# A change to a kernel

A Trainium2 kernel in Tile. Each change is traced through the code before it is run; then its result is given, and at the end why.

## The inputs

From the reference program:

~~~python
D_MODEL = 2048
BATCH = 1
SEQ = 512
DEPTH = 1
N_META = 16
BLOCK_Q = 128
SB_HEADS = 8
SB_HEAD_DIM = 128
SB_WIDTH = SB_HEADS * SB_HEAD_DIM
DIFF_HEADS = 8
DIFF_QK_DIM = 64
DIFF_V_DIM = 2 * DIFF_QK_DIM
DIFF_QK_WIDTH = DIFF_HEADS * 2 * DIFF_QK_DIM
DIFF_WIDTH = DIFF_HEADS * DIFF_V_DIM
MIX_WIDTH = SB_WIDTH + DIFF_WIDTH
IN_SIZES = (SB_WIDTH, SB_WIDTH, SB_WIDTH, SB_WIDTH,
            DIFF_QK_WIDTH, DIFF_QK_WIDTH, DIFF_WIDTH, DIFF_WIDTH)
IN_WIDTH = 4 * SB_WIDTH + 2 * DIFF_QK_WIDTH + 2 * DIFF_WIDTH
ROPE_THETA = 500000.0
ROT_DIM = DIFF_QK_DIM // 4
RMS_EPS = 1e-6
SUBLN_EPS = 1e-5
kernel_name = "hybrid_stickbreak_diffattn_layer"
_drawn_inputs = setup_inputs
def setup_inputs(seed: int = 0) -> dict:
    key = jax.random.key(seed)
    ks = jax.random.split(key, 13)
    f32 = jnp.float32
    x = jax.random.normal(ks[0], (BATCH, SEQ, D_MODEL), f32)
    meta = jax.random.normal(ks[1], (N_META, D_MODEL), f32)
    norm_w = 1.0 + 0.02 * jax.random.normal(ks[2], (DEPTH, D_MODEL), f32)
    w_in = jax.random.normal(ks[3], (DEPTH, D_MODEL, IN_WIDTH), f32) * D_MODEL ** -0.5
    q_norm_w = 1.0 + 0.02 * jax.random.normal(ks[4], (DEPTH, DIFF_QK_DIM), f32)
    k_norm_w = 1.0 + 0.02 * jax.random.normal(ks[5], (DEPTH, DIFF_QK_DIM), f32)
    lambda_q1 = 0.1 * jax.random.normal(ks[6], (DEPTH, DIFF_QK_DIM), f32)
    lambda_k1 = 0.1 * jax.random.normal(ks[7], (DEPTH, DIFF_QK_DIM), f32)
    lambda_q2 = 0.1 * jax.random.normal(ks[8], (DEPTH, DIFF_QK_DIM), f32)
    lambda_k2 = 0.1 * jax.random.normal(ks[9], (DEPTH, DIFF_QK_DIM), f32)
    subln_w = 1.0 + 0.02 * jax.random.normal(ks[10], (DEPTH, DIFF_V_DIM), f32)
    w_out = jax.random.normal(ks[11], (DEPTH, MIX_WIDTH, D_MODEL), f32) * MIX_WIDTH ** -0.5
    return {"x": x, "meta": meta, "norm_w": norm_w, "w_in": w_in,
            "q_norm_w": q_norm_w, "k_norm_w": k_norm_w,
            "lambda_q1": lambda_q1, "lambda_k1": lambda_k1,
            "lambda_q2": lambda_q2, "lambda_k2": lambda_k2,
            "subln_w": subln_w, "w_out": w_out}
def setup_inputs(seed=0):
    import zlib
    import numpy as np
    out = dict(_drawn_inputs(seed))
    spreads = {}
    factors = {'norm_w': 3.761,
     'q_norm_w': 8.0,
     'k_norm_w': 8.0,
     'lambda_q1': 6.971,
     'lambda_k2': 8.0,
     'subln_w': 22.897}
    for name, (base, spread) in spreads.items():
        noise = np.random.default_rng([zlib.crc32(name.encode()), seed]).standard_normal(out[name].shape)
        drawn = base * np.exp(spread * noise) if base else spread * noise
        out[name] = __import__('jax').numpy.asarray(drawn.astype(out[name].dtype))
    for name, factor in factors.items():
        out[name] = (out[name] * factor).astype(out[name].dtype)
    return out
~~~

## The kernel

This version passes the check below. Parts that the changes do not touch are left out, as marked.

~~~python
import math
from contextlib import ExitStack
import numpy as np
import concourse.bacc as bacc
import concourse.bass as bass
import concourse.tile as tile
from concourse import mybir
from concourse.bass_utils import run_bass_kernel_spmd
F32 = mybir.dt.float32
F32R = mybir.dt.float32r
BF16 = mybir.dt.bfloat16
AF = mybir.ActivationFunctionType
ALU = mybir.AluOpType
AX = mybir.AxisListType
P = 128
META = 16
SEQ = 512
T = META + SEQ
QH = SEQ // 2
MH = META // 2
TH = QH + MH
KT = 16
NH = 8
NB = SEQ // P
NKB = 5
UK = 4
F = 8
NS = F // (2 * UK)
NSTD = (KT - F) // UK
EPS = 1e-6
SUB_EPS = 1e-5
NEG = -1.0e30
SB_SCALE = 1.0 / math.sqrt(128.0)
DF_SCALE = 1.0 / 8.0
LAM_INIT = 0.8 - 0.6 * math.exp(-0.3 * 0)
C_ID, C_MSB, C_MDF, C_BLK, C_ONE = 0, 128, 256, 384, 512
C_COS = 640
C_SIN = C_COS + T
C_COL = C_SIN + T
C_N = C_COL + 8
M_NW, M_QW, M_KW, M_SW, M_LAM = 0, 16, 17, 18, 19
M_N = 19 + 256
SHUF = [(j + 8) if j < 8 else (j - 8) if j < 16 else j for j in range(32)]
B11, B21, B22, T1, T2, T3, T4 = range(7)
def pairs():
    o = []
    for h in range(NH):
        o += [("d_kv", h, 40 + h, 48 + h), ("d_qg", h, 32 + h, 56 + h)]
        o += [("s_kv", h, 8 + h, 16 + h), ("s_qg", h, h, 24 + h)]
    return o
def mix_order():
    return [e for h in range(NH) for e in (8 + h, h)]
def units():
    u = [(0, F + UK * n) for n in range(NSTD)]
    for e in range(2):
        for half in range(2):
            u += [(e, half * (F // 2) + UK * j) for j in range(NS)]
    u += [(1, F + UK * n) for n in range(NSTD)]
    return u
NU = len(units())
GRP = 2
def build(nc, tc, ctx, hT, win, wout, xres, prm, cst, out):
    V, S, G, PE = nc.vector, nc.scalar, nc.gpsimd, nc.tensor
    hp = tc.high_priority
    cp = ctx.enter_context(tc.tile_pool(name="cp", bufs=1))
    up = ctx.enter_context(tc.tile_pool(name="up", bufs=1))
    wp = ctx.enter_context(tc.tile_pool(name="wp", bufs=1))
    ap_ = ctx.enter_context(tc.tile_pool(name="ap", bufs=1))
    ww = ctx.enter_context(tc.tile_pool(name="ww", bufs=1))
    sp = ctx.enter_context(tc.tile_pool(name="sp", bufs=1))
    pp = ctx.enter_context(tc.tile_pool(name="pp", bufs=2, space=bass.MemoryType.PSUM))
    dp = ctx.enter_context(tc.tile_pool(name="dp", bufs=1, space=bass.MemoryType.DRAM))
    def ps_at(name):
        return pp.tile([P, 1024], F32, tag="at", name=name)
    def ps_pj(name):
        return pp.tile([P, 512], F32, tag="pj", name=name, bufs=4)
    def st_tile(name):
        return ww.tile([P, T], F32, tag="st", name=name, bufs=5)
    def w1_tile(name, dt=F32):
        return ww.tile([P, T], dt, tag="w1", name=name, bufs=2)
    def w2_tile(name, dt=F32):
        return ww.tile([P, T], dt, tag="w2", name=name, bufs=1)
    def w3_tile(name, dt=F32):
        return ww.tile([P, T], dt, tag="w3", name=name, bufs=1)
    half = lambda t: t.rearrange("p (c n) -> p c n", c=2)
    def place(t, c, q):
        return [(t[:, META + c * QH:META + (c + 1) * QH], slice(0, QH))] + (
            [] if q else [(t[:, c * MH:(c + 1) * MH], slice(QH, TH))])
    half_ps = lambda t: t.rearrange("p (c n) -> p c n", c=2)[:, :, :TH]
    def split(hi, lo, src):
        S.activation(hi, src, AF.Copy)
        V.tensor_tensor(lo, src, hi.bitcast(F32), op=ALU.subtract)
    nc.scalar.preload_act_table_set("natural_log_exp_and_others")
    pr = cp.tile([P, M_LAM], F32, name="pr")
    nc.scalar.dma_start(pr, prm[:, :M_LAM])
    plan = pairs()
    raw = {}
    wops = {}
    def w_load(s, g):
        t = wp.tile([P, GRP, UK, P], F32, tag="wr", name=f"wr{s}_{g}", bufs=4)
        nc.sync.dma_start(t, win[s, g])
        for j in range(GRP):
            raw[s, GRP * g + j] = t[:, j]
    def w_split(src, nm):
        hi = wp.tile([P, UK, P], F32R, tag="wh", name=nm + "_h", bufs=5)
        lo = wp.tile([P, UK, P], F32R, tag="wl", name=nm + "_l", bufs=5)
        split(hi, lo, src)
        return hi, lo
    def w_raw(s, which):
        if which == "e1":
            return [raw[s, n] for n in range(NSTD)]
        if which == "e2":
            return [raw[s, NU - NSTD + n] for n in range(NSTD)]
        q = ("a11", "a12", "a21", "a22").index(which)
        return [raw[s, NSTD + q * NS + j] for j in range(NS)]
    def w_prep(s, which):
        if s >= len(plan):
            return
        E = V if s == 0 else G
        nm = f"w{s}{which}"
        with hp(offset=600):
            if which == "s1":
                src = [wp.tile([P, UK, P], F32, tag="ws", name=f"ws{s}_{j}", bufs=NS) for j in range(NS)]
                for t, x, y in zip(src, w_raw(s, "a21"), w_raw(s, "a22")):
                    E.tensor_tensor(t, x, y, op=ALU.add)
                raw[s, "s"] = src
            elif which == "s2":
                src = raw[s, "s"]
                for t, x in zip(src, w_raw(s, "a11")):
                    E.tensor_tensor(t, t, x, op=ALU.subtract)
            elif which == "s4":
                src = w_raw(s, "a12")
                for t, x in zip(src, raw[s, "s"]):
                    E.tensor_tensor(t, t, x, op=ALU.subtract)
            elif which == "s3":
                src = w_raw(s, "a21")
                for t, x in zip(src, w_raw(s, "a11")):
                    E.tensor_tensor(t, x, t, op=ALU.subtract)
            else:
                src = w_raw(s, which)
            wops[s, which] = [w_split(x, f"{nm}{j}") for j, x in enumerate(src)]
    us = {}
    ut = []
    hts = {}
    ht_tags = [(ww, "st")] * 5 + [(ww, "w1")] * 2 + [(ap_, "ath"), (ap_, "atl")] * 2 + [
        (sp, "vh"), (sp, "vl"), (ww, "w2"), (ww, "w3"), (ww, "bc")]
    ht_bufs = {"st": 5, "w1": 2, "ath": 2, "atl": 2}
    def h_load(k):
        pool, tag = ht_tags.pop(0)
        hts[k] = pool.tile([P, T], F32, tag=tag, name=f"ht{k}", bufs=ht_bufs.get(tag, 1))
        nc.sync.dma_start(hts[k], hT[k])
        return hts[k]
    nw = lambda k: pr[:, M_NW + k:M_NW + k + 1]
    t = wp.tile([P, GRP, UK, P], F32, tag="wr", name="wr0_0", bufs=4)
    for j in range(GRP):
# ... lines 156 to 159 left out
    for k in range(F, KT):
# ... lines 161 to 163 left out
        hi = up.tile([P, T], F32R, tag=f"uh{k}", name=f"uh{k}")
        lo = up.tile([P, T], F32R, tag=f"ul{k}", name=f"ul{k}")
        S.activation(hi, ht, AF.Copy, scale=nw(k))
        V.scalar_tensor_tensor(lo, ht, nw(k), hi.bitcast(F32), op0=ALU.mult, op1=ALU.subtract)
        us[k] = (hi, lo)
    w_prep(0, "e2")
    for k in range(F // 2):
        if k == 2:
            w_load(0, 1)
        h1, h2 = h_load(k), h_load(k + F // 2)
        pool, tag = ((ap_, "a"), (sp, "dk"), (sp, "sk"))[k % 3]
        x = pool.tile([P, 8, TH], F32, tag=tag, name=f"x{k}")
        S.activation(x[:, 1::-1], half(h1), AF.Copy, scale=nw(k))
        V.tensor_scalar(x[:, 2:4], half(h2), nw(k + F // 2), None, op0=ALU.mult)
        V.tensor_tensor(x[:, 4], x[:, 0], x[:, 1], op=ALU.subtract)
        V.tensor_tensor(x[:, 6], x[:, 3], x[:, 0], op=ALU.subtract)
        V.tensor_tensor(x[:, 5], x[:, 3], x[:, 4], op=ALU.subtract)
        V.tensor_tensor(x[:, 7], x[:, 2], x[:, 5], op=ALU.subtract)
        hi = up.tile([P, 7, TH], F32R, tag=f"uth{k}", name=f"uth{k}")
        lo = up.tile([P, 7, TH], F32R, tag=f"utl{k}", name=f"utl{k}")
        S.activation(hi, x[:, 1:8], AF.Copy)
        (G if k == 2 else V).tensor_tensor(lo, x[:, 1:8], hi.bitcast(F32), op=ALU.subtract)
        ut.append((hi, lo))
    for g in range(2, NU // GRP - 1):
        w_load(0, g)
    ident = cp.tile([P, P], F32, name="ident")
    nc.sync.dma_start(ident, cst[:, C_ID:C_ID + P])
    cos_t = cp.tile([P, T], F32, name="cos_t")
    sin_t = cp.tile([P, T], F32, name="sin_t")
    cols = cp.tile([P, 8], F32, name="cols")
# ... lines 194 to 199 left out
    idb = cp.tile([P, P], BF16, name="idb")
    V.tensor_copy(idb, ident)
    msb = cp.tile([P, P], BF16, name="msb")
    V.tensor_copy(msb, stage[:, C_MSB - P:C_MSB])
    mdf = cp.tile([P, P], BF16, name="mdf")
    V.tensor_copy(mdf, stage[:, C_MDF - P:C_MDF])
    ones_in = cp.tile([P, P], F32R, name="ones_in")
    V.tensor_scalar(ones_in, stage[:, C_ONE - P:C_ONE], 1.0 / 16.0, None, op0=ALU.mult)
    ones_t = cp.tile([P, 1], F32, name="ones_t")
    V.memset(ones_t, 1.0)
    mhalf = cp.tile([P, 2 * NKB], F32, name="mhalf")
    V.memset(mhalf, -0.5)
    accs = []
    order = list(range(F, KT)) + [k + j for k in range(F // 2) for j in (0, F // 2)]
    for j, k in enumerate(order):
        E = V if j == 15 else G
        if j < 2:
            t = (ww, sp)[j].tile([P, T], F32, tag=("sh", "dq0")[j], name=f"acc{j}")
# ... lines 218 to 223 left out
    V.tensor_tensor(acc, acc, accs[1], op=ALU.add)
# ... lines 225 to 227 left out
    V.tensor_tensor(accl, acc, acch.bitcast(F32), op=ALU.subtract)
    rstd = cp.tile([P, T], F32, name="rstd")
# ... lines 230 to 232 left out
        cs = slice(c * TH, (c + 1) * TH)
# ... lines 234 to 238 left out
        for dst, sl in place(ms, c, False):
            V.tensor_scalar(dst, msv[:, c, sl], EPS, None, op0=ALU.add)
    S.activation(t, ms, AF.Ln)
    S.activation(rstd, t, AF.Exp, scale=-0.5)
    G.tensor_tensor(t, rstd, rstd, op=ALU.mult)
    V.tensor_tensor(t, ms, t, op=ALU.mult)
    V.tensor_scalar(t, t, -0.5, 1.5, op0=ALU.mult, op1=ALU.add)
    V.tensor_tensor(rstd, rstd, t, op=ALU.mult)
    rq = cp.tile([P, 4], F32, name="rq")
    rqs = cp.tile([P, 4], F32, name="rqs")
    nrqs = cp.tile([P, 4], F32, name="nrqs")
    rq2 = cp.tile([P, 4], F32, name="rq2")
    rk = cp.tile([P, NKB], F32, name="rk")
    rk2 = cp.tile([P, NKB], F32, name="rk2")
# ... lines 253 to 262 left out
    V.tensor_scalar(rqs, rq, SB_SCALE, None, op0=ALU.mult)
    V.tensor_scalar(nrqs, rq, -SB_SCALE, None, op0=ALU.mult)
    V.tensor_tensor(rq2, rq, rq, op=ALU.mult)
    V.tensor_tensor(rk2, rk, rk, op=ALU.mult)
    nlam = cp.tile([P, 1], F32, name="nlam")
# ... lines 268 to 271 left out
    ld = cp.tile([P, 2], F32, name="ld")
    le = cp.tile([P, 2], F32, name="le")
    V.tensor_tensor(lt, lv[:, :, 0, :], lv[:, :, 1, :], op=ALU.mult)
    V.tensor_reduce(ld, lt, axis=AX.X, op=ALU.add)
# ... lines 276 to 278 left out
    qw8 = cp.tile([P, 1], F32, name="qw8")
    V.tensor_scalar(qw8, pr[:, M_QW:M_QW + 1], DF_SCALE, None, op0=ALU.mult)
    kw = pr[:, M_KW:M_KW + 1]
    sw8 = cp.tile([P, 1], F32, name="sw8")
    V.tensor_scalar(sw8, pr[:, M_SW:M_SW + 1], 1.0 - LAM_INIT, None, op0=ALU.mult)
    def mm(o, w, u, start, stop, more=False):
        PE.matmul(o, w[0], u[0], start=start, stop=False, skip_group_check=more)
        PE.matmul(o, w[0], u[1], start=False, stop=False, skip_group_check=more)
        PE.matmul(o, w[1], u[0], start=False, stop=stop, skip_group_check=more)
    def product(o, ws, b, start, stop, more=False):
        n, m = NS * UK, o.shape[1]
        for k in range(n):
            w = [x[:, k % UK] for x in ws[k // UK]]
            u = [x[:, b, :m] for x in ut[k]]
            mm(o, w, u, start and k == 0, stop and k == n - 1, more)
    def plain(o, c, ws, start, stop, more=False, part=None):
        n, m = NSTD * UK, o.shape[1]
        for k in range(n) if part is None else range(part * UK, part * UK + UK):
            w = [x[:, k % UK] for x in ws[k // UK]]
            u = [x[:, c * TH:c * TH + m] for x in us[F + k]]
            mm(o, w, u, start and k == 0, stop and k == n - 1, more)
    def ev(name):
        return wp.tile([P, TH], F32, tag="ev", name=name, bufs=3)
    def proj_pair(s, res):
        o1, o2 = st_tile(f"o{s}a"), st_tile(f"o{s}b")
        res += [o1, o2]
        qonly = plan[s][0][2:] == "qg"
        n = QH if qonly else TH
        W = lambda which: wops[s, which]
        bank = lambda x: ps_pj(f"pj{s}{x}")[:, :n]
        def copied(n, o):
            t = ev(f"ev{s}_{n}")[:, :o.shape[1]]
            with hp(offset=600):
                S.activation(t, o, AF.Copy)
            return t
        def summed(o, c, x, y):
            with hp(offset=600):
                for dst, sl in place(o, c, qonly):
                    V.tensor_tensor(dst, x[:, sl], y[:, sl], op=ALU.add)
        if s == 0:
            b, e = bank("b"), bank("e")
            plain(b, 0, W("e1"), True, False)
            plain(e, 1, W("e1"), True, False)
            c, g = bank("c"), ps_at("pj0g")[:, :TH]
            plain(c, 0, W("e2"), True, False)
            plain(g, 1, W("e2"), True, True)
            g22 = w3_tile("g22")[:, :TH]
            S.activation(g22, g, AF.Copy)
            w_prep(s, "a11")
            w_prep(s, "s1")
            w_prep(s, "a12")
            w_prep(s, "s2")
        if s + 1 < len(plan):
            for g in range(NU // GRP):
                w_load(s + 1, g)
        a = bank("a")
        product(a, W("a11"), B11, True, True)
        m1 = copied(1, a)
        yield
        d = ps_at("pj0d")[:, :TH] if s == 0 else bank("d")
        w_prep(s, "s4")
        product(d, W("s1"), T1, True, True)
        m5 = copied(5, d)
        yield
        if s:
            b = bank("b")
            plain(b, 0, W("e1"), True, False)
            yield
            yield
        product(b, W("a12"), B21, False, True)
        summed(o1, 0, b, m1)
        w_prep(s, "s3")
        yield
        product(a, W("s2"), T2, False, True, True)
        u2 = copied(2, a)
        with hp(offset=600):
            G.tensor_tensor(m1, u2, m5, op=ALU.add)
        yield
        if s:
            e = bank("e")
            plain(e, 1, W("e1"), True, False)
            yield
            yield
        w_prep(s, "a22")
        product(e, W("s4"), B22, False, True)
        summed(o1, 1, e, m1)
        yield
        if s:
            w_prep(s, "e2")
        product(a, W("s3"), T3, False, True, True)
        u3 = copied(3, a)
        yield
        if s:
            c = bank("c")
        product(c, W("a22"), T4, s > 0, s == 0)
        w_prep(s + 1, "a11")
        yield
        if s:
            for j in range(NSTD):
                plain(c, 0, W("e2"), False, True, part=j)
                if j == NSTD - 1:
                    summed(o2, 0, c, u3)
                    w_prep(s + 1, "s1")
                yield
                plain(a, 1, W("e2"), False, True, True, part=j)
                if j < NSTD - 1:
                    yield
        else:
            summed(o2, 0, c, u3)
            w_prep(s + 1, "s1")
            with hp(offset=600):
                V.tensor_tensor(m5, m5, g22, op=ALU.add)
        w_prep(s + 1, "e1")
        summed(o2, 1, a, m5)
        yield
        w_prep(s + 1, "a12")
        w_prep(s + 1, "s2")
        yield
    at_off = [0, 256, 640, 1152]
    a_all = ap_.tile([P, 1792], F32, tag="a", name="a_all")
    G.memset(a_all, 0.0)
    a_t = [a_all[:, at_off[i]:at_off[i] + P * (i + 2)] for i in range(NB)]
    at4 = []
    for nm in ("h", "l"):
        t = ap_.tile([P, 256], F32R, tag="at4" + nm, name="at4" + nm)
        G.memset(t[:, 0:P].bitcast(F32), 0.0)
        at4.append(t)
    def v_tiles(raw_v, nm):
        G.tensor_tensor(raw_v, raw_v, rstd, op=ALU.mult)
        pt = ps_at(nm + "_pt")
        for b in range(NKB):
            m = min(P, T - b * P)
            PE.transpose(pt[:m, b * P:(b + 1) * P], raw_v[:, b * P:b * P + m], ident)
        vh = sp.tile([P, NKB, P], F32R, tag="vh", name=nm + "_vh")
        vl = sp.tile([P, NKB, P], F32R, tag="vl", name=nm + "_vl")
        pv = pt[:, :NKB * P].rearrange("p (b n) -> p b n", b=NKB)
        split(vh[:, :4], vl[:, :4], pv[:, :4])
        split(vh[:META, 4], vl[:META, 4], pv[:META, 4])
        return vh, vl
    def gate(g, nm):
        gf = g[:, META:]
        G.tensor_tensor(gf, gf, rstd[:, META:], op=ALU.mult)
        sg = w1_tile(nm + "_sg")[:, :SEQ]
        S.activation(sg, gf, AF.Sigmoid)
        G.tensor_tensor(gf, gf, sg, op=ALU.mult)
        return gf
    def s_views(ps, i):
        n = META + P * (i + 1)
        if n <= 512:
            return n, ps[:, :n], [(ps[:, :max(n, 256)], slice(0, max(n, 256)))], ps[:, n - P:n]
        v = half_ps(ps)
        return n, v, [(v[:, c], slice(c * TH, (c + 1) * TH)) for c in range(2)], v[:, 1, TH - P:]
    def sview(t, i):
        return t if i < 3 else half(t)
    def pv_product(vh, vl, nm, res):
        starts = [0, 112, 240, 256, 256]
        ops = []
        def turned(b):
            i0 = max(b - 1, 0)
            pt = ps_at(f"{nm}_at{b}")[:, :SEQ]
            kk = P if b < 4 else META
            for i in range(i0, NB):
                PE.transpose(pt[:kk, i * P:(i + 1) * P], a_t[i][:, b * P:b * P + kk], ident)
            if b < 4:
                h = ap_.tile([P, SEQ], F32R, tag="ath", name=f"{nm}_ah{b}", bufs=2)
                l = ap_.tile([P, SEQ], F32R, tag="atl", name=f"{nm}_al{b}", bufs=2)
                qs = slice(i0 * P, SEQ)
                split(h[:, qs], l[:, qs], pt[:, qs])
                h, l = h[:, starts[b]:], l[:, starts[b]:]
            else:
                h, l = at4
                split(h[:kk, P:], l[:kk, P:], pt[:kk, 3 * P:])
            ops.append((b, kk, h, l))
        turned(0)
        yield 1.3
        turned(1)
        yield 1.3
        po = ps_pj(nm + "_o")
        for n in range(NKB):
            b, kk, h, l = ops[n]
            qs = slice(starts[b], SEQ)
            for n_, (x, y) in enumerate(((vh, h), (vh, l), (vl, h))):
                PE.matmul(po[:, qs], x[:kk, b], y[:kk], start=(b == 0 and n_ == 0),
                          stop=(b == NKB - 1 and n_ == 2))
            if n + 2 < NKB:
                turned(n + 2)
            yield 1.3
        res.append(po)
    mixed_d = [dp.tile([P, SEQ], F32, tag=f"mix{e}", name=f"mixd{e}") for e in range(16)]
    def sb_keys(hd, rk_, kst):
        nm = f"sb{hd}"
        yield 0.5
        G.tensor_tensor(rk_, rk_, rstd, op=ALU.mult)
        sk = sp.tile([P, 4, T], F32R, tag="sk", name=nm + "_sk")
        split(sk[:, 0], sk[:, 1], rk_)
        kst.append(sk)
    def sb_head(hd, kst, rv, rq_, rg):
        nm = f"sb{hd}"
# ... lines 477 to 480 left out
        for i in range(NB):
# ... lines 482 to 498 left out
            yield 1.5 if i < 3 else 2.5
        vh, vl = v_tiles(rv, nm)
        yield 1
        gs = gate(rg, nm)
        res = []
        yield from pv_product(vh, vl, nm, res)
        po = res[0]
        V.tensor_tensor(gs, po, gs, op=ALU.mult)
        nc.sync.dma_start(mixed_d[hd], gs)
        yield 1
    lo_half, hi_half = slice(0, 64), slice(64, 128)
    halves = (lo_half, hi_half)
    def rope(x, ts, nm):
        n = ts.stop - ts.start
        sh = ww.tile([P, T], F32, tag="sh", name=nm + "_sh")[:, :n]
        V.stream_shuffle(sh, x, SHUF)
        G.tensor_tensor(sh, sh, sin_t[:, ts], op=ALU.mult)
        G.tensor_tensor(x, x, cos_t[:, ts], op=ALU.mult)
        V.tensor_tensor(x, x, sh, op=ALU.add)
    def small(nb, nm):
        return sp.tile([P, nb, 2], F32, tag="sm", name=nm, bufs=4)
    def rows_rsqrt(ms, nb, scale, scale2, eps, nm):
        bc = [P, nb, 2]
        m, r = small(nb, nm + "_m"), small(nb, nm + "_r")
        if scale2 is None:
            V.tensor_scalar(m, ms, eps, None, op0=ALU.add)
        else:
            V.tensor_tensor(m, ms, scale2.unsqueeze(2).to_broadcast(bc), op=ALU.mult)
            V.tensor_scalar(m, m, eps, None, op0=ALU.add)
        G.tensor_tensor(r, m, mhalf[:, :2 * nb].rearrange("p (a c) -> p a c", c=2), op=ALU.pow)
        if scale is not None:
            V.tensor_tensor(r, r, scale.unsqueeze(2).to_broadcast(bc), op=ALU.mult)
        return r
    def diff_q(hd, q, qst):
        nm = f"df{hd}"
# ... lines 534 to 536 left out
        S.activation(qf, qf, AF.Copy, scale=qw8)
# ... lines 538 to 543 left out
        for c in range(2):
            t = sp.tile([P, SEQ], F32R, tag=f"dq{c}", name=f"{nm}_qs{c}")
# ... lines 546 to 550 left out
    def diff_k(hd, k, kst):
        nm = f"df{hd}"
        ksq = w1_tile(nm + "_ksq")
        S.activation(ksq, k, AF.Square)
        S.activation(k, k, AF.Copy, scale=kw)
# ... lines 556 to 565 left out
        rd = dp.tile([2, T], F32, tag="rd", name=nm + "_rd", bufs=2)
# ... lines 567 to 569 left out
        bc = ww.tile([P, T], F32, tag="bc", name=nm + "_bc")
# ... lines 571 to 573 left out
        V.tensor_tensor(k, k, bc, op=ALU.mult)
        dk = sp.tile([P, 4, T], F32R, tag="dk", name=nm + "_dk")
# ... lines 576 to 584 left out
    def diff_head(hd, kst, rv, rq_, rg):
        nm = f"df{hd}"
# ... lines 587 to 589 left out
        for i in range(NB):
            qs = slice(i * P, (i + 1) * P)
            pts = []
            sums = sp.tile([P, 2], F32, tag="sums", name=f"{nm}_sum{i}", bufs=2)
            for c in range(2):
# ... lines 595 to 600 left out
                mxn = sp.tile([P, 1], F32, tag="mxn", name=f"{nm}_mx{i}{c}", bufs=4)
# ... lines 602 to 607 left out
            rec = sp.tile([P, 2], F32, tag="rec", name=f"{nm}_rec{i}", bufs=2)
            V.reciprocal(rec, sums)
            cf = sp.tile([P, 1], F32, tag="cf", name=f"{nm}_cf{i}", bufs=2)
# ... lines 611 to 614 left out
        vh, vl = v_tiles(rv, nm)
        yield 1
        gs = gate(rg, nm)
        res = []
        yield from pv_product(vh, vl, nm, res)
        po = res[0]
        osq = w1_tile(nm + "_osq")[:, :SEQ]
        S.activation(osq, po, AF.Square)
        V.tensor_tensor(gs, po, gs, op=ALU.mult)
# ... lines 624 to 628 left out
        rd = dp.tile([1, SEQ], F32, tag="ro", name=nm + "_ro", bufs=2)
        nc.sync.dma_start(rd.rearrange("o (b p) -> p (o b)", p=P), r[:, :, 0])
        bc = ww.tile([P, T], F32, tag="bc", name=nm + "_bo")[:, :SEQ]
        nc.sync.dma_start(bc, rd.to_broadcast([P, SEQ]))
        V.scalar_tensor_tensor(gs, gs, sw8, bc, op0=ALU.mult, op1=ALU.mult)
        nc.sync.dma_start(mixed_d[8 + hd], gs)
        yield 1
    class Pace:
        def __init__(self):
            self.gen, self.left = None, 0.0
        def start(self, gen):
            self.drain()
            self.gen, self.left = gen, 0.0
        def tick(self):
            self.left -= 1
            while self.gen is not None and self.left <= 0:
                x = next(self.gen, None)
                if x is None:
                    self.gen = None
                else:
                    self.left += x
        def drain(self):
            while self.gen is not None:
                self.left = 0
                self.tick()
    pace, early = Pace(), Pace()
    for s in range(0, len(plan), 2):
        kind, hd = plan[s][0], plan[s][1]
        res, kst = [], []
        for _ in proj_pair(s, res):
            pace.tick()
        early.start((diff_k if kind == "d_kv" else sb_keys)(hd, res[0], kst))
        for _ in proj_pair(s + 1, res):
            early.tick()
            pace.tick()
        early.drain()
        pace.start((diff_head if kind == "d_kv" else sb_head)(hd, kst, *res[1:]))
    pace.drain()
    spare = []
    for k in range(F // 2):
        for x in "hl":
            t = up.tile([P, 3, SEQ], F32R, tag=f"ut{x}{k}", name=f"mut{x}{k}")
            spare += [t[:, j] for j in range(3)]
    for k in range(F, KT):
        for x in "hl":
            if len(spare) < 32:
                spare.append(up.tile([P, SEQ], F32R, tag=f"u{x}{k}", name=f"mu{x}{k}"))
    mh, ml = spare[0:32:2], spare[1:32:2]
    for n, e in enumerate(mix_order()):
        mr = st_tile(f"mr{n}")[:, :SEQ]
        nc.sync.dma_start(mr, mixed_d[e])
        split(mh[n], ml[n], mr)
    for dc in range(4):
        if dc % 2 == 0:
            pss = [ps_pj(f"po{dc}_{j}") for j in range(4)]
        else:
            pss = [ps_at(f"po{dc}_{j}") for j in range(2)]
            pss = [pss[j // 2][:, (j % 2) * 512:(j % 2) * 512 + 512] for j in range(4)]
        for g in range(8):
            wr = wp.tile([P, 2, 512], F32, tag="wr", name=f"wor{dc}_{g}", bufs=4)
            nc.sync.dma_start(wr, wout[dc, g])
            for e2 in range(2):
                e = 2 * g + e2
                wh, wl = w_split(wr[:, e2].rearrange("p (a b) -> p a b", a=UK), f"wo{dc}_{e}")
                wh, wl = (t.rearrange("p a b -> p (a b)") for t in (wh, wl))
                for tb in range(NB):
                    ts = slice(tb * P, (tb + 1) * P)
                    for n, (lhs, rhs) in enumerate(((mh, wh), (mh, wl), (ml, wh))):
                        PE.matmul(pss[tb], lhs[e][:, ts], rhs, start=(e == 0 and n == 0),
                                  stop=(e == 15 and n == 2))
        for tb in range(NB):
            xr = w1_tile(f"xr{dc}_{tb}")[:, :512]
            nc.sync.dma_start(xr, xres[tb * P:(tb + 1) * P, dc * 512:(dc + 1) * 512])
            V.tensor_tensor(xr, pss[tb], xr, op=ALU.add)
            nc.sync.dma_start(out[tb * P:(tb + 1) * P, dc * 512:(dc + 1) * 512], xr)
def constants():
    c = np.zeros((P, C_N), np.float32)
    r = np.arange(P)
    c[:, C_ID:C_ID + P] = np.eye(P)
    c[:, C_MSB:C_MSB + P] = np.where(r[None, :] >= r[:, None], NEG, 0.0)
    c[:, C_MDF:C_MDF + P] = np.where(r[None, :] > r[:, None], NEG, 0.0)
    c[:, C_BLK:C_BLK + P] = np.where(r[None, :] // 64 == r[:, None] // 64, 1.0 / 64.0, 0.0)
    c[:, C_ONE:C_ONE + P] = 1.0 / 128.0
    inv = (np.float32(500000.0) ** (-np.arange(0, 16, 2, dtype=np.float32) / np.float32(16))).astype(np.float32)
    ang = np.arange(T, dtype=np.float32)[None, :] * inv[:, None]
    cos, sin = np.cos(ang).astype(np.float32), np.sin(ang).astype(np.float32)
    c[:, C_COS:C_COS + T] = 1.0
    for b in (0, 64):
        c[b:b + 8, C_COS:C_COS + T] = cos
        c[b + 8:b + 16, C_COS:C_COS + T] = cos
        c[b:b + 8, C_SIN:C_SIN + T] = -sin
        c[b + 8:b + 16, C_SIN:C_SIN + T] = sin
    c[:64, C_COL] = 1.0 / 64.0
    c[64:, C_COL + 1] = 1.0 / 64.0
    c[0, C_COL + 2] = 1.0
    c[:, C_COL + 4:C_COL + 6] = 1.0 / 128.0
    return c
def kernel(x, meta, norm_w, w_in, q_norm_w, k_norm_w, lambda_q1, lambda_k1,
           lambda_q2, lambda_k2, subln_w, w_out):
    f = lambda a: np.asarray(a)
    x, meta, w_in, w_out = f(x), f(meta), f(w_in), f(w_out)
    rows = [x[0, :QH], meta[:MH], x[0, QH:], meta[MH:]]
    hT = np.ascontiguousarray(np.concatenate(rows, 0).T.reshape(KT, P, T))
    w4 = w_in[0].reshape(KT, P, 64, P)
    ks = np.array([[k0 + j for j in range(UK)] for _, k0 in units()])
    es = np.array([[(e1, e2)[e] for e, _ in units()] for _, _, e1, e2 in pairs()])
    wi = np.empty((len(pairs()), NU // GRP, P, GRP, UK, P), np.float32)
    for s in range(len(pairs())):
        for n in range(NU):
            wi[s, n // GRP, :, n % GRP] = w4[ks[n], :, es[s, n], :].transpose(1, 0, 2)
    wo = np.ascontiguousarray(w_out[0].reshape(16, P, 2048)[mix_order()].reshape(8, 2, P, 4, 512).transpose(3, 0, 2, 1, 4))
    lam = np.concatenate([f(a).reshape(64) for a in (lambda_q1, lambda_k1, lambda_q2, lambda_k2)])
    prm = np.concatenate([
        f(norm_w)[0].reshape(KT, P).T,
        np.tile(f(q_norm_w)[0], 2)[:, None],
        np.tile(f(k_norm_w)[0], 2)[:, None],
        f(subln_w)[0][:, None],
        np.broadcast_to(lam[None, :], (P, 256))], axis=1)
    prm = np.ascontiguousarray(prm)
    arrays = {"in_hT": hT, "in_win": wi, "in_wout": wo, "in_x": np.ascontiguousarray(x[0]),
              "in_prm": prm, "in_cst": constants()}
    nc = bacc.Bacc("TRN2", target_bir_lowering=False, num_devices=1)
    args = [nc.dram_tensor(n, a.shape, mybir.dt.from_np(a.dtype), kind="ExternalInput").ap()
            for n, a in arrays.items()]
    out = nc.dram_tensor("out_0_dram", (SEQ, 2048), F32, kind="ExternalOutput").ap()
    with tile.TileContext(nc, schedule_with_timeline_sim=True) as tc, ExitStack() as ctx:
        build(nc, tc, ctx, *args, out)
    r = run_bass_kernel_spmd(nc, [arrays], core_ids=[0])
    return r.results[0]["out_0_dram"].reshape(1, SEQ, 2048)
~~~

## The check

Each version is built for the chip and then run in the instruction-level simulator with its race detector on. The run must end, and the outputs must be finite and agree with the reference within bounds. A version can fail by a data race, a semaphore race, a deadlock, NaN or inf, wrong values, a read of memory that it has not written, or a refusal by the build. The simulator fills memory that was never written with NaN and refuses most reads of bytes that still belong to an earlier tile. Tile gives a tile its slot at its first write; tiles of one tag take their slots in the order in which the code first writes them, while other ready work may be reordered; a deadlock over slots is found when the kernel is built.

## Change 1, to the kernel above

~~~diff
--- before.py
+++ after.py
@@ -48,6 +48,8 @@
         o += [("d_kv", h, 40 + h, 48 + h), ("d_qg", h, 32 + h, 56 + h)]
         o += [("s_kv", h, 8 + h, 16 + h), ("s_qg", h, h, 24 + h)]
     return o
+def out_pairs():
+    return [("o", 2 * i, 2 * i, 2 * i + 1) for i in range(8)]
 def mix_order():
     return [e for h in range(NH) for e in (8 + h, h)]
 def units():
@@ -59,7 +61,7 @@
     return u
 NU = len(units())
 GRP = 2
-def build(nc, tc, ctx, hT, win, wout, xres, prm, cst, out):
+def build(nc, tc, ctx, hT, win, wlast, xT, prm, cst, out):
     V, S, G, PE = nc.vector, nc.scalar, nc.gpsimd, nc.tensor
     hp = tc.high_priority
     cp = ctx.enter_context(tc.tile_pool(name="cp", bufs=1))
@@ -93,7 +95,9 @@
     nc.scalar.preload_act_table_set("natural_log_exp_and_others")
     pr = cp.tile([P, M_LAM], F32, name="pr")
     nc.scalar.dma_start(pr, prm[:, :M_LAM])
-    plan = pairs()
+    plan = pairs() + out_pairs()
+    last_in = len(pairs()) - 1
+    early_plain = (0, last_in, last_in + 1)
     raw = {}
     wops = {}
     def w_load(s, g):
@@ -101,6 +105,16 @@
         nc.sync.dma_start(t, win[s, g])
         for j in range(GRP):
             raw[s, GRP * g + j] = t[:, j]
+    def w_loads(s):
+        if s < len(plan):
+            gs = list(range(NU // GRP))
+            for g in [gs[0], gs[-1]] + gs[1:-1] if s in early_plain else gs:
+                w_load(s, g)
+    def prep_next(s, n):
+        normal, early = ("a11", "s1", "e1", ("a12", "s2")), ("e1", "e2", "a11", "s1")
+        steps = (early if s + 1 in early_plain else normal)[n]
+        for x in (steps,) if isinstance(steps, str) else steps:
+            w_prep(s + 1, x)
     def w_split(src, nm):
         hi = wp.tile([P, UK, P], F32R, tag="wh", name=nm + "_h", bufs=5)
         lo = wp.tile([P, UK, P], F32R, tag="wl", name=nm + "_l", bufs=5)
@@ -145,6 +159,9 @@
     ht_tags = [(ww, "st")] * 5 + [(ww, "w1")] * 2 + [(ap_, "ath"), (ap_, "atl")] * 2 + [
         (sp, "vh"), (sp, "vl"), (ww, "w2"), (ww, "w3"), (ww, "bc")]
     ht_bufs = {"st": 5, "w1": 2, "ath": 2, "atl": 2}
+    def combos(x, E=V):
+        for o, p, q in ((4, 0, 1), (6, 3, 0), (5, 3, 4), (7, 2, 5)):
+            E.tensor_tensor(x[:, o], x[:, p], x[:, q], op=ALU.subtract)
     def h_load(k):
         pool, tag = ht_tags.pop(0)
         hts[k] = pool.tile([P, T], F32, tag=tag, name=f"ht{k}", bufs=ht_bufs.get(tag, 1))
@@ -175,10 +192,7 @@
         x = pool.tile([P, 8, TH], F32, tag=tag, name=f"x{k}")
         S.activation(x[:, 1::-1], half(h1), AF.Copy, scale=nw(k))
         V.tensor_scalar(x[:, 2:4], half(h2), nw(k + F // 2), None, op0=ALU.mult)
-        V.tensor_tensor(x[:, 4], x[:, 0], x[:, 1], op=ALU.subtract)
-        V.tensor_tensor(x[:, 6], x[:, 3], x[:, 0], op=ALU.subtract)
-        V.tensor_tensor(x[:, 5], x[:, 3], x[:, 4], op=ALU.subtract)
-        V.tensor_tensor(x[:, 7], x[:, 2], x[:, 5], op=ALU.subtract)
+        combos(x)
         hi = up.tile([P, 7, TH], F32R, tag=f"uth{k}", name=f"uth{k}")
         lo = up.tile([P, 7, TH], F32R, tag=f"utl{k}", name=f"utl{k}")
         S.activation(hi, x[:, 1:8], AF.Copy)
@@ -281,6 +295,7 @@
     kw = pr[:, M_KW:M_KW + 1]
     sw8 = cp.tile([P, 1], F32, name="sw8")
     V.tensor_scalar(sw8, pr[:, M_SW:M_SW + 1], 1.0 - LAM_INIT, None, op0=ALU.mult)
+    ops = {"s": us, "t": ut}
     def mm(o, w, u, start, stop, more=False):
         PE.matmul(o, w[0], u[0], start=start, stop=False, skip_group_check=more)
         PE.matmul(o, w[0], u[1], start=False, stop=False, skip_group_check=more)
@@ -289,13 +304,13 @@
         n, m = NS * UK, o.shape[1]
         for k in range(n):
             w = [x[:, k % UK] for x in ws[k // UK]]
-            u = [x[:, b, :m] for x in ut[k]]
+            u = [x[:, b, :m] for x in ops["t"][k]]
             mm(o, w, u, start and k == 0, stop and k == n - 1, more)
-    def plain(o, c, ws, start, stop, more=False, part=None):
-        n, m = NSTD * UK, o.shape[1]
+    def plain(o, c, ws, start, stop, more=False, part=None, n=NSTD * UK):
+        m = o.shape[1]
         for k in range(n) if part is None else range(part * UK, part * UK + UK):
             w = [x[:, k % UK] for x in ws[k // UK]]
-            u = [x[:, c * TH:c * TH + m] for x in us[F + k]]
+            u = [x[:, c * TH:c * TH + m] for x in ops["s"][F + k]]
             mm(o, w, u, start and k == 0, stop and k == n - 1, more)
     def ev(name):
         return wp.tile([P, TH], F32, tag="ev", name=name, bufs=3)
@@ -315,32 +330,31 @@
             with hp(offset=600):
                 for dst, sl in place(o, c, qonly):
                     V.tensor_tensor(dst, x[:, sl], y[:, sl], op=ALU.add)
-        if s == 0:
+        early = s in early_plain
+        if early:
             b, e = bank("b"), bank("e")
             plain(b, 0, W("e1"), True, False)
             plain(e, 1, W("e1"), True, False)
-            c, g = bank("c"), ps_at("pj0g")[:, :TH]
+            c, g = bank("c"), ps_at(f"pj{s}g")[:, :n]
             plain(c, 0, W("e2"), True, False)
             plain(g, 1, W("e2"), True, True)
-            g22 = w3_tile("g22")[:, :TH]
-            S.activation(g22, g, AF.Copy)
-            w_prep(s, "a11")
-            w_prep(s, "s1")
+            for dst, sl in place(o2, 1, qonly):
+                S.activation(dst, g[:, sl], AF.Copy)
+            for x in ("a11", "s1") if s == 0 else ():
+                w_prep(s, x)
             w_prep(s, "a12")
             w_prep(s, "s2")
-        if s + 1 < len(plan):
-            for g in range(NU // GRP):
-                w_load(s + 1, g)
+        w_loads(s + 1)
         a = bank("a")
         product(a, W("a11"), B11, True, True)
         m1 = copied(1, a)
         yield
-        d = ps_at("pj0d")[:, :TH] if s == 0 else bank("d")
+        d = ps_at(f"pj{s}d")[:, :n] if early else bank("d")
         w_prep(s, "s4")
         product(d, W("s1"), T1, True, True)
         m5 = copied(5, d)
         yield
-        if s:
+        if not early:
             b = bank("b")
             plain(b, 0, W("e1"), True, False)
             yield
@@ -354,7 +368,7 @@
         with hp(offset=600):
             G.tensor_tensor(m1, u2, m5, op=ALU.add)
         yield
-        if s:
+        if not early:
             e = bank("e")
             plain(e, 1, W("e1"), True, False)
             yield
@@ -363,37 +377,150 @@
         product(e, W("s4"), B22, False, True)
         summed(o1, 1, e, m1)
         yield
-        if s:
+        if not early:
             w_prep(s, "e2")
         product(a, W("s3"), T3, False, True, True)
         u3 = copied(3, a)
         yield
-        if s:
+        if not early:
             c = bank("c")
-        product(c, W("a22"), T4, s > 0, s == 0)
-        w_prep(s + 1, "a11")
+        product(c, W("a22"), T4, not early, early)
+        prep_next(s, 0)
         yield
-        if s:
+        if not early:
             for j in range(NSTD):
                 plain(c, 0, W("e2"), False, True, part=j)
                 if j == NSTD - 1:
                     summed(o2, 0, c, u3)
-                    w_prep(s + 1, "s1")
+                    prep_next(s, 1)
                 yield
                 plain(a, 1, W("e2"), False, True, True, part=j)
                 if j < NSTD - 1:
                     yield
         else:
             summed(o2, 0, c, u3)
-            w_prep(s + 1, "s1")
+            prep_next(s, 1)
+        prep_next(s, 2)
+        if early:
             with hp(offset=600):
-                V.tensor_tensor(m5, m5, g22, op=ALU.add)
-        w_prep(s + 1, "e1")
-        summed(o2, 1, a, m5)
+                V.tensor_tensor(m5, a, m5, op=ALU.add)
+            for dst, sl in place(o2, 1, qonly):
+                V.tensor_tensor(dst, dst, m5[:, sl], op=ALU.add)
+        else:
+            summed(o2, 1, a, m5)
         yield
-        w_prep(s + 1, "a12")
-        w_prep(s + 1, "s2")
+        prep_next(s, 3)
         yield
+    def out_pair(s):
+        first, last = s in early_plain, s == len(plan) - 1
+        W = lambda which: wops[s, which]
+        bank = lambda x: ps_pj(f"pj{s}{x}")[:, :QH]
+        rows = plan[s][2:]
+        xr = [st_tile(f"xr{s}_{j}")[:, :SEQ] for j in range(2)]
+        for t, r in zip(xr, rows):
+            nc.sync.dma_start(t, xT[r])
+        xr = [half(t) for t in xr]
+        def copied(n, o):
+            t = ev(f"ev{s}_{n}")[:, :QH]
+            with hp(offset=600):
+                S.activation(t, o, AF.Copy)
+            return t
+        def add(j, c, y, E=G):
+            with hp(offset=600):
+                E.tensor_tensor(xr[j][:, c], xr[j][:, c], y, op=ALU.add)
+        def summed(j, c, o):
+            add(j, c, o, V)
+            if last or c == 1:
+                cs = slice(c if last else 0, c + 1)
+                nc.sync.dma_start(half(out[rows[j] * P:(rows[j] + 1) * P])[:, cs], xr[j][:, cs])
+        w_loads(s + 1)
+        if first:
+            n = NSTD * UK - 2
+            b, e, c = bank("b"), bank("e"), bank("c")
+            plain(b, 0, W("e1"), True, False, n=n)
+            yield 2
+            plain(e, 1, W("e1"), True, False, n=n)
+            yield 2
+            plain(c, 0, W("e2"), True, False, n=n)
+            yield 2
+            w_prep(s, "a12")
+            g = ps_at(f"pj{s}g")[:, :QH]
+            plain(g, 1, W("e2"), True, True, n=n)
+            add(1, 1, g, V)
+            yield 2
+            w_prep(s, "s2")
+            a = d = bank("a")
+        else:
+            d = bank("d")
+        w_prep(s, "s4")
+        product(d, W("s1"), T1, True, True)
+        m5 = copied(5, d)
+        add(0, 1, m5)
+        add(1, 1, m5)
+        yield 1
+        if not first:
+            a = bank("a")
+        product(a, W("a11"), B11, True, True)
+        add(0, 0, copied(1, a))
+        yield 1
+        if not first:
+            b = bank("b")
+            plain(b, 0, W("e1"), True, False)
+            yield 2
+        product(b, W("a12"), B21, False, not first)
+        if not first:
+            summed(0, 0, b)
+        w_prep(s, "s3")
+        yield 1
+        product(a, W("s2"), T2, False, True, True)
+        add(0, 1, copied(2, a))
+        yield 1
+        if not first:
+            e = bank("e")
+            plain(e, 1, W("e1"), True, False)
+            yield 2
+        w_prep(s, "a22")
+        product(e, W("s4"), B22, False, not first)
+        if not first:
+            summed(0, 1, e)
+        yield 1
+        if not first:
+            w_prep(s, "e2")
+        product(a, W("s3"), T3, False, True, True)
+        add(1, 0, copied(3, a))
+        yield 1
+        if not first:
+            c = bank("c")
+        product(c, W("a22"), T4, not first, False)
+        prep_next(s, 0)
+        yield 1
+        if first:
+            prep_next(s, 1)
+            prep_next(s, 2)
+            while pace.gen is not None:
+                yield 1
+            for j, os in enumerate(((b, e), (c, a))):
+                for cc, o in enumerate(os):
+                    for k in range(2):
+                        w = [x[:, k, j] for x in wd]
+                        u = [x[:, cc * TH:cc * TH + QH] for x in mx[KT - 2 + k]]
+                        mm(o, w, u, False, o is a or k == 1, o is a)
+                    summed(j, cc, o)
+        else:
+            for j in range(NSTD):
+                plain(c, 0, W("e2"), False, j == NSTD - 1, part=j)
+                if j == NSTD - 1:
+                    summed(1, 0, c)
+                    prep_next(s, 1)
+                yield 1
+                plain(a, 1, W("e2"), False, True, True, part=j)
+                if j < NSTD - 1:
+                    yield 1
+            prep_next(s, 2)
+            summed(1, 1, a)
+            yield 1
+        prep_next(s, 3)
+        yield 1
     at_off = [0, 256, 640, 1152]
     a_all = ap_.tile([P, 1792], F32, tag="a", name="a_all")
     G.memset(a_all, 0.0)
@@ -430,12 +557,17 @@
         return n, v, [(v[:, c], slice(c * TH, (c + 1) * TH)) for c in range(2)], v[:, 1, TH - P:]
     def sview(t, i):
         return t if i < 3 else half(t)
-    def pv_product(vh, vl, nm, res):
+    def pv_product(vh, vl, nm, res, last=False):
         starts = [0, 112, 240, 256, 256]
         ops = []
+        if last:
+            at = [ps_at(f"{nm}_at{j}") for j in range(2)]
         def turned(b):
             i0 = max(b - 1, 0)
-            pt = ps_at(f"{nm}_at{b}")[:, :SEQ]
+            if last:
+                pt = (at[0][:, :SEQ], at[1][:, :SEQ], at[1][:, SEQ:])[b % 3]
+            else:
+                pt = ps_at(f"{nm}_at{b}")[:, :SEQ]
             kk = P if b < 4 else META
             for i in range(i0, NB):
                 PE.transpose(pt[:kk, i * P:(i + 1) * P], a_t[i][:, b * P:b * P + kk], ident)
@@ -453,7 +585,7 @@
         yield 1.3
         turned(1)
         yield 1.3
-        po = ps_pj(nm + "_o")
+        po = at[0][:, SEQ:] if last else ps_pj(nm + "_o")
         for n in range(NKB):
             b, kk, h, l = ops[n]
             qs = slice(starts[b], SEQ)
@@ -465,6 +597,17 @@
             yield 1.3
         res.append(po)
     mixed_d = [dp.tile([P, SEQ], F32, tag=f"mix{e}", name=f"mixd{e}") for e in range(16)]
+    order = mix_order()
+    mx = {}
+    def m_tiles(k):
+        return tuple(up.tile([P, T], F32R, tag=f"u{x}{k}", name=f"mu{x}{k}") for x in "hl")
+    def mixed(e, gs):
+        if e in order[-2:]:
+            k = order.index(e)
+            hi, lo = mx[k] = m_tiles(k)
+            split(half(hi)[:, :, :QH], half(lo)[:, :, :QH], half(gs))
+        else:
+            nc.sync.dma_start(mixed_d[e], gs)
     def sb_keys(hd, rk_, kst):
         nm = f"sb{hd}"
         yield 0.5
@@ -501,10 +644,11 @@
         yield 1
         gs = gate(rg, nm)
         res = []
-        yield from pv_product(vh, vl, nm, res)
+        last = hd == NH - 1
+        yield from pv_product(vh, vl, nm, res, last)
         po = res[0]
         V.tensor_tensor(gs, po, gs, op=ALU.mult)
-        nc.sync.dma_start(mixed_d[hd], gs)
+        mixed(hd, gs)
         yield 1
     lo_half, hi_half = slice(0, 64), slice(64, 128)
     halves = (lo_half, hi_half)
@@ -631,7 +775,7 @@
         bc = ww.tile([P, T], F32, tag="bc", name=nm + "_bo")[:, :SEQ]
         nc.sync.dma_start(bc, rd.to_broadcast([P, SEQ]))
         V.scalar_tensor_tensor(gs, gs, sw8, bc, op0=ALU.mult, op1=ALU.mult)
-        nc.sync.dma_start(mixed_d[8 + hd], gs)
+        mixed(8 + hd, gs)
         yield 1
     class Pace:
         def __init__(self):
@@ -652,7 +796,7 @@
                 self.left = 0
                 self.tick()
     pace, early = Pace(), Pace()
-    for s in range(0, len(plan), 2):
+    for s in range(0, last_in + 1, 2):
         kind, hd = plan[s][0], plan[s][1]
         res, kst = [], []
         for _ in proj_pair(s, res):
@@ -663,44 +807,34 @@
             pace.tick()
         early.drain()
         pace.start((diff_head if kind == "d_kv" else sb_head)(hd, kst, *res[1:]))
-    pace.drain()
-    spare = []
+    ops["t"], ops["s"] = [], {k: m_tiles(k) for k in range(F, KT - 2)}
+    wds = ww.tile([P, T], F32, tag="sh", name="wds")[:, :4 * P].rearrange("p (k a n) -> p k a n", k=2, a=2)
+    nc.sync.dma_start(wds, wlast)
+    wd = [sp.tile([P, SEQ], F32R, tag=f"dq{j}", name=f"wd{j}").rearrange("p (k a n) -> p k a n", k=2, a=2)
+          for j in range(2)]
+    split(*wd, wds)
+    big = sp.tile([P, 4, T], F32, tag="dk", name="mr")
+    for k in range(F, KT - 2):
+        t = big[:, k % 4, :SEQ]
+        nc.sync.dma_start(t, mixed_d[order[k]])
+        split(*(half(x)[:, :, :QH] for x in ops["s"][k]), half(t))
     for k in range(F // 2):
-        for x in "hl":
-            t = up.tile([P, 3, SEQ], F32R, tag=f"ut{x}{k}", name=f"mut{x}{k}")
-            spare += [t[:, j] for j in range(3)]
-    for k in range(F, KT):
-        for x in "hl":
-            if len(spare) < 32:
-                spare.append(up.tile([P, SEQ], F32R, tag=f"u{x}{k}", name=f"mu{x}{k}"))
-    mh, ml = spare[0:32:2], spare[1:32:2]
-    for n, e in enumerate(mix_order()):
-        mr = st_tile(f"mr{n}")[:, :SEQ]
-        nc.sync.dma_start(mr, mixed_d[e])
-        split(mh[n], ml[n], mr)
-    for dc in range(4):
-        if dc % 2 == 0:
-            pss = [ps_pj(f"po{dc}_{j}") for j in range(4)]
-        else:
-            pss = [ps_at(f"po{dc}_{j}") for j in range(2)]
-            pss = [pss[j // 2][:, (j % 2) * 512:(j % 2) * 512 + 512] for j in range(4)]
-        for g in range(8):
-            wr = wp.tile([P, 2, 512], F32, tag="wr", name=f"wor{dc}_{g}", bufs=4)
-            nc.sync.dma_start(wr, wout[dc, g])
-            for e2 in range(2):
-                e = 2 * g + e2
-                wh, wl = w_split(wr[:, e2].rearrange("p (a b) -> p a b", a=UK), f"wo{dc}_{e}")
-                wh, wl = (t.rearrange("p a b -> p (a b)") for t in (wh, wl))
-                for tb in range(NB):
-                    ts = slice(tb * P, (tb + 1) * P)
-                    for n, (lhs, rhs) in enumerate(((mh, wh), (mh, wl), (ml, wh))):
-                        PE.matmul(pss[tb], lhs[e][:, ts], rhs, start=(e == 0 and n == 0),
-                                  stop=(e == 15 and n == 2))
-        for tb in range(NB):
-            xr = w1_tile(f"xr{dc}_{tb}")[:, :512]
-            nc.sync.dma_start(xr, xres[tb * P:(tb + 1) * P, dc * 512:(dc + 1) * 512])
-            V.tensor_tensor(xr, pss[tb], xr, op=ALU.add)
-            nc.sync.dma_start(out[tb * P:(tb + 1) * P, dc * 512:(dc + 1) * 512], xr)
+        hl = [up.tile([P, 7, TH], F32R, tag=f"ut{y}{k}", name=f"mut{y}{k}") for y in "hl"]
+        for h in range(2):
+            x = big[:, 2 * h:2 * h + 2].rearrange("p a n -> p (a n)")[:, :8 * P].rearrange("p (b n) -> p b n", b=8)
+            cs = slice(h * P, (h + 1) * P)
+            for j in range(2):
+                nc.sync.dma_start(x[:, 1 - j], half(mixed_d[order[k]])[:, j, cs])
+            nc.sync.dma_start(x[:, 2:4], half(mixed_d[order[k + F // 2]])[:, :, cs])
+            combos(x, (V, G)[h])
+            split(*(y[:, :, cs] for y in hl), x[:, 1:8])
+        ops["t"].append(hl)
+    for s in range(last_in + 1, len(plan)):
+        if s == last_in + 2:
+            ops["s"].update(mx)
+        for n in out_pair(s):
+            for _ in range(n):
+                pace.tick()
 def constants():
     c = np.zeros((P, C_N), np.float32)
     r = np.arange(P)
@@ -730,13 +864,14 @@
     rows = [x[0, :QH], meta[:MH], x[0, QH:], meta[MH:]]
     hT = np.ascontiguousarray(np.concatenate(rows, 0).T.reshape(KT, P, T))
     w4 = w_in[0].reshape(KT, P, 64, P)
-    ks = np.array([[k0 + j for j in range(UK)] for _, k0 in units()])
-    es = np.array([[(e1, e2)[e] for e, _ in units()] for _, _, e1, e2 in pairs()])
-    wi = np.empty((len(pairs()), NU // GRP, P, GRP, UK, P), np.float32)
-    for s in range(len(pairs())):
-        for n in range(NU):
-            wi[s, n // GRP, :, n % GRP] = w4[ks[n], :, es[s, n], :].transpose(1, 0, 2)
-    wo = np.ascontiguousarray(w_out[0].reshape(16, P, 2048)[mix_order()].reshape(8, 2, P, 4, 512).transpose(3, 0, 2, 1, 4))
+    o4 = w_out[0].reshape(KT, P, 16, P)[mix_order()]
+    plan = [(w4, e) for _, _, *e in pairs()] + [(o4, e) for _, _, *e in out_pairs()]
+    wi = np.empty((len(plan), NU // GRP, P, GRP, UK, P), np.float32)
+    for s, (w, es) in enumerate(plan):
+        for n, (e, k) in enumerate(units()):
+            wi[s, n // GRP, :, n % GRP] = w[k:k + UK, :, es[e], :].transpose(1, 0, 2)
+    wl = np.ascontiguousarray(o4[KT - 2:, :, :2].transpose(1, 0, 2, 3))
+    xT = np.ascontiguousarray(x[0].T.reshape(16, P, SEQ))
     lam = np.concatenate([f(a).reshape(64) for a in (lambda_q1, lambda_k1, lambda_q2, lambda_k2)])
     prm = np.concatenate([
         f(norm_w)[0].reshape(KT, P).T,
@@ -745,13 +880,13 @@
         f(subln_w)[0][:, None],
         np.broadcast_to(lam[None, :], (P, 256))], axis=1)
     prm = np.ascontiguousarray(prm)
-    arrays = {"in_hT": hT, "in_win": wi, "in_wout": wo, "in_x": np.ascontiguousarray(x[0]),
+    arrays = {"in_hT": hT, "in_win": wi, "in_wlast": wl, "in_xT": xT,
               "in_prm": prm, "in_cst": constants()}
     nc = bacc.Bacc("TRN2", target_bir_lowering=False, num_devices=1)
     args = [nc.dram_tensor(n, a.shape, mybir.dt.from_np(a.dtype), kind="ExternalInput").ap()
             for n, a in arrays.items()]
-    out = nc.dram_tensor("out_0_dram", (SEQ, 2048), F32, kind="ExternalOutput").ap()
+    out = nc.dram_tensor("out_0_dram", (2048, SEQ), F32, kind="ExternalOutput").ap()
     with tile.TileContext(nc, schedule_with_timeline_sim=True) as tc, ExitStack() as ctx:
         build(nc, tc, ctx, *args, out)
     r = run_bass_kernel_spmd(nc, [arrays], core_ids=[0])
-    return r.results[0]["out_0_dram"].reshape(1, SEQ, 2048)
+    return np.ascontiguousarray(r.results[0]["out_0_dram"].T).reshape(1, SEQ, 2048)
~~~

### Trace

**Step 1. Hunks in order.**
- `out_pairs`, `plan`, `early_plain`: plan has 32 + 8 = 40 entries; `early_plain` = (0, 31, 32).
- `build` signature: `wlast`, `xT` replace `wout`, `xres`; `out` becomes (2048, 512).
- `w_loads`, `prep_next`: order of the `wr` loads and of the `wh`/`wl` splits.
- `combos`: the four subtractions as a function.
- `ops`, `product`, `plain`: operands looked up by name; `plain` gains `n`.
- `proj_pair`: the s = 0 branch now also serves s = 31; the e2 product goes to `o2` (tag `st`) in place of `g22` (`w3`).
- `out_pair`: new; four `pj` banks, one `at` tile, two `st`, `ev`.
- `pv_product(last)`: two `at` tiles carry three transpose areas and `po`.
- `mixed`: the last two heads go to `uh14/ul14` and `uh15/ul15`, not DRAM.
- Tail: `wds` (`sh`), `wd` (`dq0/1`), `big` (`dk`), new `uth/utl` and `uh/ul` tiles.
- Host: `wi`, `wl`, `xT`, transposed result.

**Step 2. Which weights are prepared before use?** NSTD = 2, NS = 1, NU = 8, four groups: g0 = e1, g1 = a11,a12, g2 = a21,a22, g3 = e2. For s = 1 `prep_next(0, …)` gives a11, s1, e1, a12+s2, as before. For s = 31, `proj_pair(30)` prepares e1, e2, a11, s1; the early branch adds a12, s2, then s4, s3, a22. For s = 32 the same four come from `prep_next(31, …)`, and `out_pair` adds the rest. For s = 33 the normal set arrives, and `w_prep(s, "e2")` runs under `if not first`. At s = 39 `w_loads(40)` and `w_prep` return on the length test. Every `W(...)` key exists.

**Step 3. Do in-place steps spoil a raw tile?** s2 overwrites `ws` after s1 was split; s4 overwrites a12 after a12 was split; s3 overwrites a21 after s1 read it. In `out_pair` the order a12, s2, s4, s3, a22 keeps this. All of these operands are in SBUF, so GpSimd may take them.

**Step 4. Slots of `wr` and `wh`.** Loads for 31 go g0, g3, g1, g2 into slots that stage 30 frees; its last reads (a22, then e2's split) come before `prep_next(30, 0)`. e1 + e2 + a11 fill five `wh` slots, and s1 is sixth: it needs e1 released, which `plain(b…)` and `plain(e…)` of s = 31 do without s1. No cycle arises.

**Step 5. `st` slots at s = 31.** The last diff head holds v, q, g; s = 30 holds two. `o31b` is now first written early, by `S.activation(dst, g[:, sl], AF.Copy)`. Might that hold an `at` slot that the head needs in order to free an `st` slot? One `at` slot remains for the head, and `diff_q` fills the `dq` tiles from q before the scores use them. The exact reads are partly left out (`diff_head`, `diff_q`). `o31a` can follow `sb_keys`, which splits o30a into `sk`, freed when head 6 drained. The printed lines contain no cycle. At s = 0 the ht tiles in `st` have their readers traced before.

**Step 6. `pj` banks.** At s = 31, b, e, c, a take all four, and the diff head's `_o` may come fifth. It waits until `summed(o1, 0, b, m1)` releases b, which needs only `m1` and o31a. At s = 32 b, e, c, a stay until `while pace.gen is not None` ends. Would the last stick-breaking head need a fifth bank? `po = at[0][:, SEQ:] if last else …` avoids it; `v_tiles` uses `ps_at`. Lines of `sb_head` are left out, but `s_views` with n = 528 and `half_ps` fits the 1024-wide `at` tile. The stage's g is an `at` tile read by `add(1, 1, g, V)`, so it leaves without waiting on the head.

**Step 7. `pv_product(last)`.** An `at` tile is 4 KiB, two banks. b = 0, 3 use at0 low; b = 1, 4 at1 low; b = 2 at1 high; po at0 high. po's `start` clears one 2 KiB bank, which no transpose shares; the Trainium skill's PSUM page limits the zero region to that bank and the written quadrants. Reuse at b = 3 writes after the splits of b = 0 read; both are accesses to the same tile, which Tile orders. b = 0 starts at column 0, so all 512 columns are begun.

**Step 8. Algebra of `proj_pair` early.** o2 c1 = g + (a + m5): `m5 = a + m5`, then `dst += m5`. For s = 31, n = 256 and `place` gives only the token slice; `gate` reads `g[:, META:]`. At s = 0 both slices 0:256 and 256:264 are copied.

**Step 9. Algebra of `out_pair`.** Row 0: c0 = x + m1 + b; c1 = x + m5 + u2 + e. Row 1: c0 = x + u3 + c; c1 = x + m5 + a (u3 plus plain). For the first, plain runs n = 6 (keys 8..13); `g` supplies row 1 c1, and the last loop adds keys 14, 15 to b, e (j = 0) and c, a (j = 1). `wlast` is [P, k, column, P], matching `x[:, k, j]`. In the first, d and a share a bank; `product(a, …, True, True)` rewrites it after `copied(5, d)`, the same-tile dependency holding it back. `summed` stores both halves at c = 1, after c = 0 was summed; for s = 39 each half separately. GpSimd adds take only `ev` copies; PSUM operands go to VectorE, one each.

**Step 10. Who writes the right-hand sides?** `order` ends 15, 7, so `mixed(15)` fills key 14 and `mixed(7)` key 15; both are in `mx` before the final loop, as the pace has ended. `ops["s"].update(mx)` happens at s = 33. Keys 8..13 are heads 4 to 6, stored before `diff_head` 7 began. If `mixed(15)` is traced before a later read of `us[14]`, the new tile waits for the release, which depends on all accessors; those plains need nothing from it.

**Step 11. `big` and the combos.** `big[:, 2h:2h+2]` is 1056 words, 1024 used as 8×128. `x[:, 1 - j]` receives half j, as `x[:, 1::-1]` did; x2, x3 take the partner block. cs covers 0:128 and 128:256, so columns 0..255 of `mut` are written; `m` = 256 reads no more. `half(hi)[:, :, :QH]` writes 0..255 and 264..519; `c * TH` reads exactly these. The 8 columns left unwritten are not read.

**Step 12. Other tags and groups.** `sh`, `dq`, `dk` belong to the diff heads, finished before, and they keep their sizes. The matmul operands of `out_pair` are F32R written by `split`. Groups b, e, c close at k = 1 of the last loop; a carries `skip_group_check`. The local `ops` in `pv_product` and the local `early` do not touch the outer names.

**Step 13. Host.** `o4` permutes contraction blocks by `mix_order`, columns by 128; `xT` and `out` are transposed alike; the final `.T` restores order.

**Step 14. Weighing.** No step ended in a fault. The riskiest access is s = 32 holding all four `pj` banks while the last head runs; `po = at[0][:, SEQ:] if last` closes it, with some of `sb_head` unseen. Numerically, the split products match those already used for the input projection. The forecast is a pass.

Verdict before the run: it passes the check (chance of passing: 82 in 100).

### Result

The version passed the check.

## Why change 1 passed

A near version deadlocked:

~~~text
DeadlockException: Deadlock detected!
Tile mr1_14273 (needed by I-14286, InstDMACopy from kernel.py::814) is waiting for a slot of tag 'dk' of pool 'sp' (bufs=1); all of that tag's slots are held by mr0_14272.
Tile muh8_14250 (needed by I-14275, InstActivation from kernel.py::93) is waiting for a slot of tag 'uh8' of pool 'up' (bufs=1); all of that tag's slots are held by uh8_96.
Tile muh10_14254 (needed by I-14281, InstActivation from kernel.py::93) is waiting for a slot of tag 'uh10' of pool 'up' (bufs=1); all of that tag's slots are held by uh10_106.
[cut]
~~~

From that version to this one (the hunks that bear on the fault; 9 others are left out):

~~~diff
--- before.py
+++ after.py
@@ -789,5 +797,5 @@
                 self.tick()
     pace, early = Pace(), Pace()
-    for s in range(0, len(plan), 2):
+    for s in range(0, last_in + 1, 2):
         kind, hd = plan[s][0], plan[s][1]
         res, kst = [], []
@@ -800,28 +808,29 @@
         early.drain()
         pace.start((diff_head if kind == "d_kv" else sb_head)(hd, kst, *res[1:]))
-    order = mix_order()
-    ops["t"], ops["s"] = [], {}
-    for k in range(F, KT):
-        ops["s"][k] = tuple(up.tile([P, T], F32R, tag=f"u{x}{k}", name=f"mu{x}{k}") for x in "hl")
-    wds = ww.tile([P, T], F32, tag="sh", name="wds")[:, :2 * P].rearrange("p (a n) -> p a n", a=2)
+    ops["t"], ops["s"] = [], {k: m_tiles(k) for k in range(F, KT - 2)}
+    wds = ww.tile([P, T], F32, tag="sh", name="wds")[:, :4 * P].rearrange("p (k a n) -> p k a n", k=2, a=2)
     nc.sync.dma_start(wds, wlast)
-    wd = [sp.tile([P, SEQ], F32R, tag=f"dq{j}", name=f"wd{j}")[:, :2 * P].rearrange("p (a n) -> p a n", a=2)
+    wd = [sp.tile([P, SEQ], F32R, tag=f"dq{j}", name=f"wd{j}").rearrange("p (k a n) -> p k a n", k=2, a=2)
           for j in range(2)]
     split(*wd, wds)
-    mrs = [sp.tile([P, 4, SEQ], F32, tag="dk", name=f"mr{j}") for j in range(2)]
-    for k in range(F, KT - 1):
-        t = mrs[(k - F) // 4][:, k % 4]
+    big = sp.tile([P, 4, T], F32, tag="dk", name="mr")
+    for k in range(F, KT - 2):
+        t = big[:, k % 4, :SEQ]
         nc.sync.dma_start(t, mixed_d[order[k]])
         split(*(half(x)[:, :, :QH] for x in ops["s"][k]), half(t))
     for k in range(F // 2):
-        x = sp.tile([P, 8, QH], F32, tag="dk", name=f"mx{k}")
-        for j in range(2):
-            nc.sync.dma_start(x[:, 1 - j], half(mixed_d[order[k]])[:, j])
-        nc.sync.dma_start(x[:, 2:4], half(mixed_d[order[k + F // 2]]))
-        combos(x)
-        hl = [up.tile([P, 7, TH], F32R, tag=f"ut{y}{k}", name=f"mut{y}{k}")[:, :, :QH] for y in "hl"]
-        split(*hl, x[:, 1:8])
+        hl = [up.tile([P, 7, TH], F32R, tag=f"ut{y}{k}", name=f"mut{y}{k}") for y in "hl"]
+        for h in range(2):
+            x = big[:, 2 * h:2 * h + 2].rearrange("p a n -> p (a n)")[:, :8 * P].rearrange("p (b n) -> p b n", b=8)
+            cs = slice(h * P, (h + 1) * P)
+            for j in range(2):
+                nc.sync.dma_start(x[:, 1 - j], half(mixed_d[order[k]])[:, j, cs])
+            nc.sync.dma_start(x[:, 2:4], half(mixed_d[order[k + F // 2]])[:, :, cs])
+            combos(x, (V, G)[h])
+            split(*(y[:, :, cs] for y in hl), x[:, 1:8])
         ops["t"].append(hl)
     for s in range(last_in + 1, len(plan)):
+        if s == last_in + 2:
+            ops["s"].update(mx)
         for n in out_pair(s):
             for _ in range(n):
~~~

The change makes `plan = pairs() + out_pairs()`, 32 + 8 = 40 entries, so a head loop over `len(plan)` would also send stages 32 to 39 through `proj_pair`. It is kept right by `for s in range(0, last_in + 1, 2)`: `last_in` is 31, so s ends at 30 and `proj_pair` at 31. Only `out_pair` then reads the weights of stage 32.

The near version still had `range(0, len(plan), 2)`, then ran `out_pair` over the same stages. Nothing after stage 39 prepares e1, e2, a11 or s1 of stage 32 again: `w_prep(40)` returns, and the `out_pair` printed here prepares only a12, s2, s4, s3 and a22 for that stage. So, if the near version prepared stage 32 in the order printed here (its own lines for that are left out), `out_pair(32)` reads the old `wops`: e1, e2, a11 and s1, of which e1, e2 and a11, 2 + 2 + 1 = 5 tiles, take all five `wh` slots. They stay held until that read. Its `plain` needs `muh8`, which the message shows waiting for `uh8`. `uh8` cannot be released, because `proj_pair(33)` and later stages also read it, and their weights need `wh` slots. The ring closes.

`mr1` waiting for `mr0` is likely downstream: `mr0` frees only after the splits into `muh8` to `muh11`, and the message shows `muh8` and `muh10` stuck. The `wh` link comes from the code; the printed part of the message names no `wh` tile. Tile frees a slot only after every access to its tile; that a deadlock over slots is found at build is from the statement of the check.

On a chip. No chip run of this version is shown, and a pass in the simulator leaves that open.

The trace in hindsight. The forecast was right. Step 4 did the count nearest the real risk: "e1 + e2 + a11 fill five `wh` slots", which recounts as 2 + 2 + 1. It frees them by stage order, but no step checks the bound `last_in + 1`, on which the same freeing for stage 32 rests; step 14 ranks the `pj` banks first instead.

Step 6 is false in "which needs only `m1` and o31a": `summed(o1, 0, b, m1)` also needs `product(b, W("a12"), B21, False, True)`, hence the a12 weights. Step 5 leaves out, in "One `at` slot remains for the head", that `d` of s = 31 is an `at` tile too, by `ps_at(f"pj{s}d")`.

Steps 5 and 6 rested partly on left-out lines of `diff_head`, `diff_q` and `sb_head`. The pass settles their slot doubts: this version builds without a cycle in `st`, `at` or `pj`.

To carry over. When a plan list gains entries for a new kind of stage, check every loop bounded by its length. A stage traced twice, with weights that are not prepared again in between, keeps those weight tiles held until the second reader, which can close a ring of slots.
